# Two-layer long-convolution mixer with dense feed-forward and routed expert blocks

A Trainium2 kernel in Tile, and a series of changes to it. Each change is traced through the code, then its result is given.

Each layer normalises 256 tokens into `n`, transposes them in `to_T`, and runs a mixer whose projections, filter transforms and gated convolutions end in `residual`. Layer 0 is followed by a dense feed-forward, and layer 1 by a routed expert block that accumulates into `h_t` in `scatter`. TensorE runs most fp32 products as three matmuls on high and low parts; VectorE, ScalarE and GpSimd do the elementwise work, and weights stream through the buffers that `Weights` hands out. Filter work is interleaved with the projections by `fill`, which pops one entry of `steps` per call. Tile derives the semaphores and gives each tagged tile one of its pool's slots, for example seven for `big`, three for `mm`, four for `acc` and one for `h_t`.

## The inputs

The reference program's inputs, by name, type and shape:

~~~text
x: float32 [1, 256, 1024]
ln_in_g: float32 [1024]
ln_in_b: float32 [1024]
w_in: float32 [2, 1024, 8192]
conv_a_w: float32 [2, 3, 1024]
conv_h_w: float32 [2, 3, 3072]
conv_h_b: float32 [2, 3072]
flt_w1: float32 [2, 33, 64]
flt_b1: float32 [2, 64]
flt_freq: float32 [2, 64]
flt_w2: float32 [2, 64, 64]
flt_b2: float32 [2, 64]
flt_w3: float32 [2, 64, 2048]
hyena_bias: float32 [2, 1024]
w_a_out: float32 [2, 1024, 1024]
w_h_out: float32 [2, 1024, 1024]
w_o: float32 [2, 1024, 1024]
ln_mix_g: float32 [2, 1024]
ln_mix_b: float32 [2, 1024]
ffn_w1: float32 [1, 1024, 2816]
ffn_w3: float32 [1, 1024, 2816]
ffn_w2: float32 [1, 2816, 1024]
moe_router: float32 [1, 1024, 8]
moe_w1: float32 [1, 8, 1024, 3584]
moe_w3: float32 [1, 8, 1024, 3584]
moe_w2: float32 [1, 8, 3584, 1024]
ln_ffn_g: float32 [2, 1024]
ln_ffn_b: float32 [2, 1024]
~~~

## The kernel

This version passes the check below. Parts that the changes do not touch are left out, as marked.

~~~python
import math
from contextlib import ExitStack
import numpy as np
import concourse.bass as bass
import concourse.tile as tile
from concourse import mybir
from concourse.bass import ds
F32 = mybir.dt.float32
F32R = mybir.dt.float32r
BF16 = mybir.dt.bfloat16
I32 = mybir.dt.int32
U32 = mybir.dt.uint32
AF = mybir.ActivationFunctionType
ALU = mybir.AluOpType
P = 128
S = 256
D = 1024
KT = D // P
DEPTH = 2
N_LN = 1 + 2 * DEPTH
NF = 22
NE = 8
NG = 7
NX = 2
NB = 7
NH = 6
HALF = 1024
CAP = 96
LEAN = {"ranks": (0, 1, 5, 2, 6, 3, 4, 7), "wide": (1, 2, 3, 4), "units": ((0,), (1, 2), (3, 4), (5,), (6, 7))}
FULL = {"ranks": (0, 6, 1, 2, 7, 3, 4, 5), "wide": (0, 1, 2, 3, 4, 5), "units": ((0,), (1, 2), (3, 4), (5,), (6,), (7,))}
ALPHA = (2 * DEPTH) ** 0.25
LN_EPS = 1e-5
MAGIC = 12582912.0
TWO_PI = 2.0 * math.pi
# ... lines 35 to 38 left out
PI_F = float(np.nextafter(np.float32(math.pi), np.float32(0)))
V_LN = 0
V_CAW = V_LN + N_LN * 2 * KT
V_CHW = V_CAW + DEPTH * 3 * 8
V_CHB = V_CHW + DEPTH * 3 * 24
V_BIAS = V_CHB + DEPTH * 24
V_RT = V_BIAS + DEPTH * 8
V_N = V_RT + KT * NE
A_ORDER = [(j, w) for j in range(4) for w in range(3)]
class Weights:
    def __init__(self, tc, nc, wt_pool, hl_pool, nbuf, ahead):
        self.nc, self.hlp = nc, hl_pool
        self.src, self.raw, self.parts = [], {}, {}
        self.nd = self.ns = self.nu = 0
        self.ahead = ahead
        self.tc, self.after = tc, ()
        self.ins = []
        self.halved = ()
        self.whole = None
        self.free = [(lambda: wt_pool.tile([P, 2048], F32, name="wt"), True)] * nbuf
    def extend(self, alloc, n, stays=True):
        new = [lambda t=alloc(): t for _ in range(n)]
        self.free = [(t, stays) for t in new] + self.free
        self.load()
        return new
    def fork(self):
        w = Weights(self.tc, self.nc, None, None, 0, 0)
        w.src, w.raw, w.free = self.src, dict(self.raw), list(self.free)
        w.nd, w.nu, w.whole, w.halved = self.nd, self.nu, self.whole, self.halved
        return w
    def add(self, ap):
        self.src.append(ap)
    def chunk(self, n):
        return self.src[n]() if callable(self.src[n]) else self.src[n]
# ... lines 73 to 86 left out
    def split(self, upto):
        ins = ()
        while self.ns < min(upto, 2 * (len(self.src) if self.whole is None else self.whole)):
# ... lines 90 to 92 left out
            hl = self.hlp.tile([P, 2, HALF], F32R, name="hl", tag="hl")
# ... lines 94 to 107 left out
        return ins
    def behind(self, back=0):
        st = ExitStack()
        for i in self.ins[-1 - back]:
            st.enter_context(self.tc.issue_after(i))
        return st
    def next(self, mixed=False):
        n = self.nu
        self.nu += 1
        def cols(o, w):
            h, o = 2 * n + o // HALF, o % HALF
            self.split((2 * n if mixed else h) + 1 + self.ahead)
            self.parts.pop(2 * n - 1, None)
            if not mixed:
                self.parts.pop(h - 1, None)
            return tuple(p[:, o:o + w] for p in self.parts[h])
        return cols
def whole(W):
    n = W.nu
    W.nu += 1
    W.load(n + 1)
    t, a = W.raw[n]
    def done():
        del W.raw[n]
        if a[1]:
            W.free.append(a)
        W.load()
    return t, done
def hilo(nc, hi, lo, src):
    a = nc.scalar.activation(hi, src, AF.Copy)
    v = nc.vector.tensor_tensor(out=lo, in0=src, in1=hi.bitcast(F32), op=ALU.subtract)
    return a.ins, v.ins
def mm3(nc, out, lhs, rhs, start, stop):
    (ah, al), (bh, bl) = lhs, rhs
    nc.tensor.matmul(out, ah, bh, start=start, stop=False)
    nc.tensor.matmul(out, ah, bl, start=False, stop=False)
    nc.tensor.matmul(out, al, bh, start=False, stop=stop)
def down_order(last):
    if last:
        return [(k, tt, hf) for tt in range(2) for hf in range(2) for k in range(2)]
    return [(k, tt, hf) for k in range(2) for tt in range(2) for hf in range(2)]
def groups(g):
    return [q for q in (2 * g, 2 * g + 1) if q < NG]
NS = (NG + 1) // 2
def add_moe(W, items, up, down):
    prev = None
    def downs(e, g):
        for c in range(2):
            for q in groups(g):
                W.add(down(e, 2 * q + c))
# ... lines 158 to 166 left out
def body(tc, nc, x, vec, rows, fg, winT, zT, fw1, fw2, fb, fw3, w_in, w_ao, w_ho, w_o, w13, w2,
# ... lines 168 to 170 left out
    consts = ctx.enter_context(tc.tile_pool(name="consts", bufs=1))
    hp = ctx.enter_context(tc.tile_pool(name="hp", bufs=1))
    small = ctx.enter_context(tc.tile_pool(name="small", bufs=4))
    psum = ctx.enter_context(tc.tile_pool(name="psum", bufs=1, space=bass.MemoryType.PSUM))
    def mm_bank(shape=(P, 2, 256)):
        t = psum.tile(list(shape), F32, name="mm", tag="mm", bufs=3)
        return t
    def acc_bank(shape=(P, 512)):
        t = psum.tile(list(shape), F32, name="acc", tag="acc", bufs=4)
        return t
    def tp_bank(shape=(P, 4, P)):
        t = psum.tile(list(shape), F32, name="tp", tag="tp", bufs=1)
        return t
    def warm(n, after=None):
        if not n:
            return
        t = mm_bank([P, 4, P])
        with ExitStack() as st:
            if after is not None:
                st.enter_context(tc.issue_after(after.ins))
            for _ in range(n):
                nc.tensor.matmul(t, ones_b, ones_b[:, None, :].to_broadcast([P, 4, P]), start=True, stop=True)
    dctx = ExitStack()
    wts = dctx.enter_context(tc.tile_pool(name="wts", bufs=3, side="right"))
    hls = dctx.enter_context(tc.tile_pool(name="hls", bufs=NH, side="right"))
    big = ctx.enter_context(tc.tile_pool(name="big", bufs=NB))
    mix = ExitStack()
    xp = mix.enter_context(tc.tile_pool(name="xp", bufs=1))
    tmp = mix.enter_context(tc.tile_pool(name="tmp", bufs=10))
    def big8(shape, dt=F32):
        t = big.tile(list(shape), dt, name="big", tag="big")
        return t
    def t2k(shape=(P, 2, 256), dt=F32):
        t = tmp.tile(list(shape), dt, name="t2k", tag="t2k")
        return t
# ... lines 206 to 210 left out
    vec_s = consts.tile([P, V_N], F32)
    id_s = consts.tile([P, P], F32)
    nc.sync.dma_start(id_s, cst[0])
    cst_s = consts.tile([P, 3, P], F32)
    tri_s, ones_s, iota_s = (cst_s[:, q] for q in range(3))
    zT_s = xp.tile([33, S], F32)
    fw1_s = xp.tile([33, DEPTH, 64], F32)
    fw2_s = xp.tile([64, DEPTH, P], F32)
    fb_s = xp.tile([P, DEPTH, 3], F32)
    tri_b = consts.tile([P, P], BF16)
    ones_b = consts.tile([P, P], BF16)
    mhalf = consts.tile([P, 2], F32)
    nc.vector.memset(ones_b, 1.0)
    nc.vector.memset(mhalf, -0.5)
    def ln_g(i):
        return vec_s[:, V_LN + i * 2 * KT:V_LN + i * 2 * KT + KT]
    def ln_b(i):
        return vec_s[:, V_LN + i * 2 * KT + KT:V_LN + (i + 1) * 2 * KT]
    def vcol(base, i):
        return vec_s[:, base + i:base + i + 1]
    W = Weights(tc, nc, wts, hls, 3, NH - 1)
# ... lines 232 to 256 left out
    def of_rank(t, e, *q):
        if e == 0:
            return t[(0, *q)]
        return lambda: t[(ds(order[order["plan"]["ranks"][e]], 1), *q)].rearrange("o p f -> (o p) f")
# ... lines 261 to 269 left out
    ff = xp.tile([P, 2, 4, P], F32R)
    gg = xp.tile([P, 4, 2, P], F32R)
    fl = xp.tile([P, S], F32R)
# ... lines 273 to 275 left out
    def sin_of(ps, l):
        b, which, n = ps[1], ps[2], ps[3]
        a = t2k([n, 256])
        nc.vector.tensor_scalar(out=a, in0=ps[0], scalar1=fb_s[:n, l, which:which + 1],
                                scalar2=fb_s[:n, l, 1:2], op0=ALU.add, op1=ALU.mult)
        q = t2k([n, 256])
        nc.vector.tensor_scalar(out=q, in0=a, scalar1=1.0 / TWO_PI, scalar2=MAGIC, op0=ALU.mult, op1=ALU.add)
        nc.vector.tensor_scalar(out=q, in0=q, scalar1=-MAGIC, scalar2=None, op0=ALU.add)
        for c in (C1, C2, C3):
            nc.vector.scalar_tensor_tensor(out=a, in0=q, scalar=-c, in1=a, op0=ALU.mult, op1=ALU.add)
        last["sin"] = nc.vector.tensor_scalar(out=a, in0=a, scalar1=-PI_F, scalar2=PI_F, op0=ALU.max, op1=ALU.min)
        last["sina"] = nc.scalar.activation(b, a, AF.Sin)
    kern = {}
    def flt_bank(l, shape=(P, 2, 256)):
        return acc_bank(shape) if l == 0 else mm_bank(shape)
    def flt_h(l, which):
# ... lines 292 to 298 left out
        ps = flt_bank(l, [n, S])
        nc.tensor.matmul(ps, lhs, rhs, start=True, stop=True)
        t = xp.tile([n, S], F32, name="fh", tag="fh")
        sin_of((ps, t, 2 * which, n), l)
        if which == 0:
            fs[l, "h"] = t
        else:
            fs[l] = xp.tile([P, S], F32R, name="fr", tag="fr"), fl
            nc.scalar.activation(fs[l][0], t, AF.Copy)
            nc.vector.tensor_tensor(out=fl[:64], in0=t[:64], in1=fs[l][0][:64].bitcast(F32), op=ALU.subtract)
    def flt_load(l, ct):
        if ct < 8:
            wn = tmp.tile([P, S], F32, name="wn", tag="wn", bufs=3)
            nc.sync.dma_start(wn, winT[ct])
            w3 = tmp.tile([P, 2, P], F32, name="w3", tag="w3", bufs=2)
            nc.sync.dma_start(w3, fw3[l, ct])
            fs[l, "w", ct] = wn, w3
    def flt_w(l, ct):
        if (l, "w", ct) in fs:
            wn, w3 = fs.pop((l, "w", ct))
            wr = tmp.tile([P, 2, P], F32R, name="wr", tag="wr", bufs=2)
            with tc.issue_after(last["sina"].ins):
                nc.scalar.activation(wr, w3, AF.Copy)
            nc.vector.tensor_tensor(out=wr[64:], in0=w3[64:], in1=wr[64:].bitcast(F32), op=ALU.subtract)
            fs[l, "p", ct] = wn, wr
            flt_load(l, ct + 2)
    def flt_c(l, ct):
        flt_w(l, ct)
        wn, wr = fs.pop((l, "p", ct))
        ps = flt_bank(l)
        for s in range(2):
            nc.tensor.matmul(ps[:, s], wr[:, s], fs[l][0], start=True, stop=False)
            nc.tensor.matmul(ps[:, s], wr[:, s], fs[l][1], start=False, stop=True)
        if ct != 4 or l == 0:
            flt_w(l, ct + 1)
        hw = t2k()
        nc.vector.tensor_tensor(out=hw, in0=ps, in1=wn[:, None, :].to_broadcast([P, 2, S]), op=ALU.mult)
        ss = small.tile([P, 2], F32, name="ss", tag="ss")
        sd = t2k()
        for s in range(2):
            nc.scalar.activation(sd[:, s], hw[:, s], AF.Square, accum_out=ss[:, s:s + 1])
        rn = small.tile([P, 2], F32, name="rn", tag="rn")
        nc.gpsimd.tensor_scalar(out=rn, in0=ss, scalar1=1e-6, scalar2=None, op0=ALU.add)
        nc.gpsimd.tensor_tensor(out=rn, in0=rn, in1=mhalf, op=ALU.pow)
        for s in range(2):
            nc.scalar.activation(hw[:, s], hw[:, s], AF.Copy, scale=rn[:, s:s + 1])
        nc.gpsimd.memset(hw[:, 1, 0:1], 0.0)
        for s, op in enumerate((ALU.add, ALU.subtract)):
            nc.gpsimd.tensor_tensor(out=sd[:, s], in0=hw[:, 0], in1=hw[:, 1], op=op)
        fs[l, "sd", ct] = sd
    def flt_t(l, ct):
        q = ct // 2
        if ct % 2 == 0:
            fs[l, "k", q] = big8([P, 2, 2, 2, 256], F32R)
        kq = fs[l, "k", q]
        sd = fs.pop((l, "sd", ct))
        tb = acc_bank([P, 2, 2, P]) if l == 0 else tp_bank([P, 2, 2, P])
        for s in range(2):
            for pt in range(2):
                nc.tensor.transpose(tb[:, s, pt], sd[:, s, pt::2], id_s)
        c = slice((ct % 2) * P, (ct % 2 + 1) * P)
        hilo(nc, kq[:, 0, :, :, c], kq[:, 1, :, :, c], tb)
    def flt_d(l, q, later=None):
        half = q // 2
        if q % 2 == 0:
            kern[l, half] = big8([P, 2, 2, 512])
        kk = kern[l, half]
        kq = fs.pop((l, "k", q))
        c = slice((q % 2) * 256, (q % 2 + 1) * 256)
        for re in range(2):
            ps = flt_bank(l)
            for r in range(2):
                q = 2 * r + re
                mm3(nc, ps[:, r], (ff[:, 0, q], ff[:, 1, q]), (kq[:, 0, re, r], kq[:, 1, re, r]), True, True)
            if later is None:
                a, b = t2k([P, 256]), ps[:, 1]
                nc.scalar.activation(a, ps[:, 0], AF.Copy)
            else:
                t = t2k()
                nc.scalar.activation(t, ps, AF.Copy)
                a, b = t[:, 0], t[:, 1]
            def combine(re=re, a=a, b=b):
                nc.vector.tensor_tensor(out=kk[:, re, 0, c], in0=b, in1=a, op=ALU.add)
                nc.vector.tensor_tensor(out=kk[:, re, 1, c], in0=a, in1=b, op=ALU.subtract)
            if later is None:
                combine()
            else:
                later.append(combine)
    fs = {}
    steps = []
    def fill():
        if steps:
            for f, *a in steps.pop(0):
                f(*a)
    h_t = hp.tile([P, 2, D], F32, name="h_t", tag="h_t")
    last = {}
    def stats(t, tt):
        st = small.tile([P, 2, 6], F32, name="st", tag="st")
        for hf in range(2):
            nc.vector.bn_stats(out=st[:, hf], in_=t[:, tt, hf * 512:(hf + 1) * 512])
        mv = small.tile([P, 2], F32, name="mv", tag="mv")
        nc.vector.bn_aggr(out=mv, in_=st)
        rs = small.tile([P, 1], F32, name="rs", tag="rs")
        nc.vector.tensor_scalar(out=rs, in0=mv[:, 1:2], scalar1=LN_EPS, scalar2=None, op0=ALU.add)
        last["pow"] = nc.gpsimd.tensor_tensor(out=rs, in0=rs, in1=mhalf[:, 0:1], op=ALU.pow)
        return mv, rs
    def norm(t, tt):
        mv, rs = stats(t, tt)
        for hf in range(2):
            c = slice(hf * 512, (hf + 1) * 512)
            last["norm"] = nc.vector.tensor_scalar(out=t[:, tt, c], in0=t[:, tt, c], scalar1=mv[:, 0:1], scalar2=rs,
                                                   op0=ALU.subtract, op1=ALU.mult)
    gb = {}
    def load_gb(i):
        t = big8([P, 2, D])
        src = rows[i]
        with tc.issue_after(last["pow"].ins):
            nc.gpsimd.dma_start(t, bass.AP(tensor=src.tensor, offset=src.offset, ap=[[0, P], [D, 2], [1, D]]))
        gb[i] = t
    def h_from_n(i, n, behind):
        g = gb.pop(i)
        with tc.issue_after(behind):
            go = nc.vector.memset(h_t[:, :, 0:1], 0.0)
        with tc.issue_after(go.ins):
            for tt in range(2):
                nc.gpsimd.tensor_tensor(out=h_t[:, tt], in0=n[:, tt], in1=g[:, 0], op=ALU.mult)
                nc.gpsimd.tensor_tensor(out=h_t[:, tt], in0=h_t[:, tt], in1=g[:, 1], op=ALU.add)
    def to_T(i, n, want_parts=True):
        xf = big8([P, KT, S])
        xh = xl = None
        if want_parts:
            xh = hp.tile([P, KT, S], F32R, name="xh", tag="xh")
            xl = hp.tile([P, KT, S], F32R, name="xl", tag="xl")
        tbs = [acc_bank([P, 2, 2, P]) for _ in range(4)]
        for tt in range(2):
            for kp in range(4):
                for k in range(2):
                    kk = 2 * kp + k
                    ins = nc.tensor.transpose(tbs[kp][:, k, tt], n[:, tt, kk * P:(kk + 1) * P], id_s)
            warm((8, 10 if want_parts else 2)[tt], ins)
        for kp in range(4):
            tb = tbs[kp]
            k0 = 2 * kp
            for k in range(2):
                kk = k0 + k
                g, b = ln_g(i)[:, kk:kk + 1], ln_b(i)[:, kk:kk + 1]
                if kp % 2:
                    ev = nc.vector.tensor_scalar(out=xf[:, kk], in0=tb[:, k], scalar1=g, scalar2=b, op0=ALU.mult,
                                                 op1=ALU.add)
                else:
                    ea = nc.scalar.activation(xf[:, kk], tb[:, k], AF.Identity, bias=b, scale=g)
            if want_parts:
                W.after = hilo(nc, xh[:, k0:k0 + 2], xl[:, k0:k0 + 2], xf[:, k0:k0 + 2])
                last["xl"] = W.after[1]
        if not want_parts:
            W.after = ea.ins, ev.ins
        return xf, xh, xl
    def residual(banks):
        r = big8([P, 2, D])
        for tt in range(2):
            for hf in range(2):
                c = slice(hf * 512, (hf + 1) * 512)
                nc.vector.scalar_tensor_tensor(out=r[:, tt, c], in0=h_t[:, tt, c], scalar=ALPHA,
                                               in1=banks[tt][hf], op0=ALU.mult, op1=ALU.add)
            norm(r, tt)
        return r
    def proj(parts, xs):
        xh, xl = xs
        ps = mm_bank()
        for pt in range(2):
            for k in range(KT):
                mm3(nc, ps[:, pt], parts(pt * D + k * P, P), (xh(k), xl(k)), k == 0, k == KT - 1)
        return ps
    def conv_taps(o, src, wbase, pt):
        last["conv"] = nc.vector.scalar_tensor_tensor(out=o[:, pt, 1:], in0=src[:, pt, :S - 1], scalar=vcol(wbase, 3 * pt),
                                       in1=o[:, pt, 1:], op0=ALU.mult, op1=ALU.add)
        nc.vector.scalar_tensor_tensor(out=o[:, pt, :S - 1], in0=src[:, pt, 1:], scalar=vcol(wbase, 3 * pt + 2),
                                       in1=o[:, pt, :S - 1], op0=ALU.mult, op1=ALU.add)
    def conv_h(ps, o, l, ct):
        wb = V_CHW + l * 72 + ct * 3
        for pt in range(2):
            nc.scalar.activation(o[:, pt], ps[:, pt], AF.Identity, bias=vcol(V_CHB, l * 24 + ct + pt),
                                 scale=vcol(wb, 3 * pt + 1))
            conv_taps(o, ps, wb, pt)
    def g_parts(a):
        gh = xp.tile([P, 256], F32R, name="gh", tag="gh", bufs=4)
        gl = xp.tile([P, 256], F32R, name="gl", tag="gl", bufs=4)
        hilo(nc, gh, gl, a)
        return gh, gl
    def mixer(l, xh, xl, n):
        xs = (lambda k: xh[:, k], lambda k: xl[:, k])
        def fill0():
            if l == 0:
                fill()
        z = big8([P, KT, S])
        zp = {}
        def z_parts(j):
            tb = tp_bank([P, 2, 2, P])
            for tt in range(2):
                for c in range(2):
                    nc.tensor.transpose(tb[:, tt, c], z[:, 2 * j + c, tt::2], id_s)
            src = tb.rearrange("p t c q -> p t (c q)")
            half = j // 2
            if j % 2 == 0:
                zp[half] = big8([P, 2, 2, 512], F32R)
            cs = slice((j % 2) * 256, (j % 2 + 1) * 256)
            hilo(nc, zp[half][:, 0, :, cs], zp[half][:, 1, :, cs], src)
        for j in range(4):
            ps = proj(W.next(), xs)
            if l == 0 and j == 2:
                with W.behind():
                    hilo(nc, ff[:, 0], ff[:, 1], fg_raw[:, 0])
                    hilo(nc, gg[:, :, 0], gg[:, :, 1], fg_raw[:, 1])
            v = t2k()
            conv_h(ps, v, l, 2 * j)
            fill0()
            ps = proj(W.next(), xs)
            x1 = t2k()
            conv_h(ps, x1, l, 8 + 2 * j)
            nc.gpsimd.tensor_tensor(out=z[:, 2 * j:2 * j + 2], in0=v, in1=x1, op=ALU.mult)
            if j:
                z_parts(j - 1)
            if j == 2 - l:
                h_from_n(2 * l, n, last["conv"].ins)
            fill0()
        x0 = big8([P, KT, S])
        def x0_chunk(j):
            ps = proj(W.next(), xs)
            conv_h(ps, x0[:, 2 * j:2 * j + 2], l, 16 + 2 * j)
        sp = {}
        def dft_a(half):
            zz = zp[half]
            u = []
            for q in range(4):
                a = acc_bank()
                mm3(nc, a, (ff[:, 0, q], ff[:, 1, q]), (zz[:, 0, q // 2], zz[:, 1, q // 2]), True, True)
                u.append(a)
            sums, diffs = [], []
            for re in range(2):
                a = t2k([P, 512])
                b = t2k([P, 512])
                nc.scalar.activation(a, u[re], AF.Copy)
                nc.vector.tensor_tensor(out=b, in0=u[2 + re], in1=a, op=ALU.add)
                nc.vector.tensor_tensor(out=a, in0=a, in1=u[2 + re], op=ALU.subtract)
# ... lines 543 to 545 left out
        def dft_b(half, q):
            kk = kern[l, half]
            xr, xi = sp[half][q]
            a = t2k([P, 512])
            b = t2k([P, 512])
            nc.vector.tensor_tensor(out=a, in0=xr, in1=kk[:, 0, q], op=ALU.mult)
            nc.vector.tensor_tensor(out=b, in0=xi, in1=kk[:, 1, q], op=ALU.mult)
            nc.vector.tensor_tensor(out=xr, in0=xr, in1=kk[:, 1, q], op=ALU.mult)
            nc.vector.tensor_tensor(out=xi, in0=xi, in1=kk[:, 0, q], op=ALU.mult)
            nc.gpsimd.tensor_tensor(out=a, in0=a, in1=b, op=ALU.subtract)
            nc.gpsimd.tensor_tensor(out=xr, in0=xr, in1=xi, op=ALU.add)
            sp[half][q] = a, xr
        def dft_c(half):
            yh = big8([P, 4, 512], F32R)
            yl = big8([P, 4, 512], F32R)
            for re in range(2):
                a, b = (sp[half][q][re] for q in range(2))
                c = t2k([P, 512])
                nc.gpsimd.tensor_tensor(out=c, in0=a, in1=b, op=ALU.add)
                nc.gpsimd.tensor_tensor(out=a, in0=a, in1=b, op=ALU.subtract)
                hilo(nc, yh[:, re], yl[:, re], c)
                hilo(nc, yh[:, 2 + re], yl[:, 2 + re], a)
            sp[half] = yh, yl
        yhalf = {}
        def idft(half):
            yh, yl = sp.pop(half)
            o = big8([P, 2, 4, S], F32R)
            for cp in range(2):
                t = t2k([P, 2, P, 2])
                for c in range(2):
                    ps = acc_bank([P, 2, 2, P])
                    cs = slice((2 * cp + c) * P, (2 * cp + c + 1) * P)
                    for r in range(2):
                        q = 2 * r
                        nc.tensor.matmul(ps[:, r], yh[:, q, cs], gg[:, q], start=True, stop=False)
                        nc.tensor.matmul(ps[:, r, 0], yl[:, q, cs], gg[:, q, 0], start=False, stop=False)
                        nc.tensor.matmul(ps[:, r, 0], yl[:, q + 1, cs], gg[:, q + 1, 0], start=False, stop=False)
                        nc.tensor.matmul(ps[:, r], yh[:, q + 1, cs], gg[:, q + 1], start=False, stop=True)
                    ct = half * 4 + 2 * cp + c
                    v = t[:, c].rearrange("p m r -> p r m")
# ... lines 586 to 590 left out
                t = t.rearrange("p c m r -> p c (m r)")
                nc.gpsimd.tensor_tensor(out=t, in0=t, in1=x0[:, ct:ct + 2], op=ALU.mult)
                hilo(nc, o[:, 0, 2 * cp:2 * cp + 2], o[:, 1, 2 * cp:2 * cp + 2], t)
            yhalf[half] = o
        yah = {}
        def a_chunk(j, which, st):
            ps = proj(W.next(), xs)
            wb = V_CAW + l * 24 + 2 * j * 3
            if which == 0:
                st["c"] = t2k()
                nc.scalar.activation(st["c"], ps, AF.Copy)
            elif which == 1:
                c = st["c"]
                nc.vector.tensor_tensor(out=c, in0=ps, in1=c, op=ALU.mult)
                o = t2k()
                st["o"] = o
                for pt in range(2):
                    nc.scalar.activation(o[:, pt], c[:, pt], AF.Copy, scale=vcol(wb, 3 * pt + 1))
                    conv_taps(o, c, wb, pt)
            else:
                o = st["o"]
                nc.vector.tensor_tensor(out=o, in0=ps, in1=o, op=ALU.mult)
                if j % 2 == 0:
                    yah[j // 2] = big8([P, 2, 4, S], F32R)
                q = 2 * (j % 2)
                hilo(nc, yah[j // 2][:, 0, q:q + 2], yah[j // 2][:, 1, q:q + 2], o)
        sts = [{} for _ in range(4)]
        chunks = [(x0_chunk, j) for j in range(4)] + [(a_chunk, j, w, sts[j]) for j, w in A_ORDER]
        o = 4 if l == 0 else 1
        after = {1: [(z_parts, 3)]}
        for q, ev in enumerate(([(dft_a, 0)], [(dft_b, 0, 0)], [(dft_b, 0, 1)], [(dft_a, 1), (dft_c, 0)], [(dft_b, 1, 0)],
                                [(dft_b, 1, 1), (idft, 0)], [], [(dft_c, 1)], [], [], [], [(idft, 1)])):
            after[o + q] = after.get(o + q, []) + ev
        for q, (f, *a) in enumerate(chunks):
            f(*a)
            fill0()
            for g, *b in after.get(q, ()):
                g(*b)
        yas = (lambda k: yah[k // 4][:, 0, k % 4], lambda k: yah[k // 4][:, 1, k % 4])
        yhs = (lambda k: yhalf[k // 4][:, 0, k % 4], lambda k: yhalf[k // 4][:, 1, k % 4])
        acc = [[acc_bank() for _ in range(2)] for _ in range(2)]
        def wo(j, m):
            w = W.next(j == 3)
            for k, tt, hf in down_order(j == 3):
                ts = slice(tt * P, (tt + 1) * P)
                mm3(nc, acc[tt][hf], (m[k][0][:, ts], m[k][1][:, ts]),
                    w(k * D + hf * 512, 512), j == 0 and k == 0, j == 3 and k == 1)
        prev = None
        if l == 0:
            with W.behind():
                nc.scalar.activation(tri_b, tri_s, AF.Copy)
            steps.extend([[(flt_h, 1, 0)], [], [(flt_h, 1, 1)], [], [(flt_c, 1, 0)], [(flt_c, 1, 1)]]
                         + [[(flt_t, 1, c - 2), (flt_c, 1, c)] for c in (2, 3)] + [[(flt_t, 1, 2)], [(flt_t, 1, 3), (flt_w, 1, 5)]])
        for j in range(4):
            ps = proj(W.next(), xs)
            ga = t2k()
            nc.scalar.activation(ga, ps, AF.Sigmoid)
            fill0()
            ps = proj(W.next(), yas)
            nc.vector.tensor_tensor(out=ga, in0=ps, in1=ga, op=ALU.mult)
# ... lines 651 to 657 left out
            nc.vector.tensor_tensor(out=ga, in0=ga, in1=gh, op=ALU.add)
            if l == 1 and j == 1:
                W.extend(lambda: big8([P, 2048]), 3)
            if prev is not None:
                wo(j - 1, prev)
# ... lines 663 to 665 left out
    def ffn(xh, xl, n):
        acc = [[acc_bank() for _ in range(2)] for _ in range(2)]
        g = {}
        def up(f):
            w = W.next()
            ps = mm_bank()
            for s in range(2):
                for k in range(KT):
                    mm3(nc, ps[:, s], w(s * D + k * P, P), (xh[:, k], xl[:, k]), k == 0, k == KT - 1)
            a = t2k([P, 256])
            nc.scalar.activation(a, ps[:, 0], AF.Silu)
            last["gate"] = nc.vector.tensor_tensor(out=a, in0=ps[:, 1], in1=a, op=ALU.mult)
            g[f] = g_parts(a)
        def down(i):
            w = W.next(i == NF // 2 - 1)
            gs = g.pop(2 * i), g.pop(2 * i + 1)
            for k, tt, hf in down_order(i == NF // 2 - 1):
                ts = slice(tt * P, (tt + 1) * P)
                mm3(nc, acc[tt][hf], (gs[k][0][:, ts], gs[k][1][:, ts]),
                    w(k * D + hf * 512, 512), i == 0 and k == 0, i == NF // 2 - 1 and k == 1)
        for f in range(NF):
            up(f)
            if f == 2:
                h_from_n(1, n, last["gate"].ins)
            if NF - 9 <= f:
                fill()
            if f >= 2 and f % 2 == 0:
                down(f // 2 - 1)
        down(NF // 2 - 1)
        return acc
    def dump(name, t):
        if name in dbg:
            nc.sync.dma_start(dbg[name], t)
    warm(20)
    for tt in range(2):
        norm(n_t, tt)
    W.after = (last["norm"].ins,)
    W.split(1)
    xf, xh, xl = to_T(0, n_t)
    W.split(2)
    with W.behind():
        flt_h(0, 0)
    W.after = (last["sin"].ins,)
    steps.extend([[], [], [(flt_h, 0, 1)], [(flt_c, 0, 0)], [(flt_c, 0, 1)]])
    for c in range(2, 8):
        steps.append([(flt_t, 0, c - 2), (flt_c, 0, c)] + ([(flt_d, 0, c // 2 - 2)] if c in (4, 6) else []))
    steps.extend([[(flt_t, 0, 6), (flt_d, 0, 2)], [(flt_t, 0, 7)], [(flt_d, 0, 3)]])
    load_gb(0)
    dump("xf0", xf)
    li = 0
    for l in range(DEPTH):
        acc = mixer(l, xh, xl, n_t)
        li += 1
        if l == 1:
            mix.close()
            wts2 = dctx.enter_context(tc.tile_pool(name="wts2", bufs=NX, side="right"))
            W.extend(lambda: wts2.tile([P, 2048], F32, name="wt"), NX)
            W.parts.clear()
            W.extend(lambda: hls.tile([P, 2048], F32, name="wt", tag="hl"), NH)
            W.extend(lambda: big8([P, 2048]), NB - 5)
        else:
            load_gb(li)
        n_t = residual(acc)
        if l == 0:
            later = []
            flt_d(1, 0, later)
            flt_d(1, 1, later)
            xf, xh, xl = to_T(li, n_t)
            with tc.issue_after(W.after[1]):
                for f in later:
                    f()
            flt_c(1, 4)
            flt_c(1, 5)
            dump("xf1", xf)
            steps.extend([[(flt_t, 1, c - 2), (flt_c, 1, c)] for c in (6, 7)]
                         + [[(flt_t, 1, 6)], [(flt_t, 1, 7)]])
            acc = ffn(xh, xl, n_t)
            li += 1
            load_gb(li)
            n_t = residual(acc)
            later = []
            flt_d(1, 2, later)
            flt_d(1, 3, later)
            xf, xh, xl = to_T(li, n_t)
            with tc.issue_after(W.after[1]):
# ... lines 751 to 754 left out
    warm(8)
    xf, _, _ = to_T(li, n_t, want_parts=False)
    def rt(shape, name, dt=F32):
        t = hp.tile(list(shape), dt, name=name, tag=name)
        return t
# ... lines 760 to 770 left out
    hx = hp.tile([P, 2, D], F32, name="xh", tag="xh")
    def turn_back(tt, hf):
        b = acc_bank([P, 4, P])
        for k in range(4):
            nc.tensor.transpose(b[:, k], xf[:, 4 * hf + k, tt * P:(tt + 1) * P], id_s)
        return b.rearrange("p k c -> p (k c)")
    def h_half(tt, hf, bank):
        c = slice(hf * 512, (hf + 1) * 512)
        if tt:
            return nc.vector.tensor_copy(hx[:, tt, c], bank)
        return nc.scalar.activation(hx[:, tt, c], bank, AF.Copy)
    lge = mm_bank([NE, S])
    def logits(hf):
        for k in (4 * hf, 4 * hf + 2, 4 * hf + 1, 4 * hf + 3):
            ins = nc.tensor.matmul(lge, vec_s[:, V_RT + k * NE:V_RT + (k + 1) * NE], xf[:, k], start=k == 0,
                                   stop=k == KT - 1)
        return ins
    with tc.issue_after(logits(0).ins):
        back = [turn_back(tt, 0) for tt in range(2)]
    with ExitStack() as st:
        for q in W.after:
            st.enter_context(tc.issue_after(q))
        for tt in range(2):
            h_half(tt, 0, back[tt])
    ins = logits(1)
    lgs = consts.tile([NE, S], F32, name="lgs", tag="lgs")
    cp = nc.scalar.activation(lgs, lge, AF.Copy)
    lgp = tp_bank([P, 2, NE])
    with tc.issue_after(ins.ins):
        back = [turn_back(0, 1)]
        for tt in range(2):
            ins = nc.tensor.transpose(lgp[:, tt], lgs[:, tt * P:(tt + 1) * P], id_s[:NE, :NE])
    with tc.issue_after(ins.ins):
        back.append(turn_back(1, 1))
    warm(8, ins)
    nc.vector.tensor_copy(lg, lgp)
    for tt in range(2):
# ... lines 808 to 815 left out
    rk = tp_bank([P, 3, NE])
    nc.tensor.matmul(rk[:, 0], tri_b, mask[:, 0], start=True, stop=True)
    nc.tensor.matmul(rk[:, 1], ones_b, mask[:, 0], start=True, stop=False)
    nc.tensor.matmul(rk[:, 1], tri_b, mask[:, 1], start=False, stop=True)
    nc.tensor.matmul(rk[:, 2], ones_b, mask[:, 0], start=True, stop=False)
    warm(6, nc.tensor.matmul(rk[:, 2], ones_b, mask[:, 1], start=False, stop=True))
    nc.vector.scalar_tensor_tensor(out=posm, in0=rk[:, :2], scalar=1.0, in1=mask, op0=ALU.add, op1=ALU.mult)
    nc.vector.tensor_scalar(out=posm, in0=posm, scalar1=-1.0, scalar2=None, op0=ALU.add)
    def moe_pools(stack):
        return {"mo": stack.enter_context(tc.tile_pool(name="mo", bufs=1))}
    def one_hot(pools, cols):
        g = pools["mo"].tile([P, 2, sum(n for _, n in cols)], F32, name="oneh", tag="oneh")
        o = 0
        for col, n in cols:
            for tt in range(2):
                last["oneh"] = nc.vector.tensor_scalar(out=g[:, tt, o:o + n], in0=iota_s[:, :n], scalar1=col(tt), scalar2=None,
                                                       op0=ALU.is_equal)
            o += n
        return g
    def gather(xe, g, half):
        n = g.shape[-1]
        for c in range(2):
            ps = acc_bank([P, 2, n])
            k = 4 * half + 2 * c
            for q in range(2):
                for tt in range(2):
                    nc.tensor.matmul(ps[:, q], hx[:, tt, (k + q) * P:(k + q + 1) * P], g[:, tt], start=tt == 0, stop=tt == 1)
            if c:
                last["xv"] = nc.vector.tensor_copy(xe[:, k:k + 2], ps)
            else:
                last["xa"] = nc.scalar.activation(xe[:, k:k + 2], ps, AF.Copy)
    def new_xe(pools, g):
        return pools["mo"].tile([P, KT, g.shape[-1]], F32, name="xe", tag="xe", bufs=2)
    def slots_T(pools, g):
        n = g.shape[-1]
        tb = tp_bank([P, 2, P])
        for tt in range(2):
            nc.tensor.transpose(tb[:n, tt], g[:, tt], id_s)
        t = pools["mo"].tile([P, 2, P], F32R, name="gt", tag="gt", bufs=2)
        nc.scalar.activation(t[:n], tb[:n], AF.Copy)
        if n > 64:
            nc.scalar.activation(t[CAP:], tb[64:CAP], AF.Copy)
        return t
    def moe_run(pools, W, items, get_x, get_gt, comb_col, hook, wide=lambda e: True):
# ... lines 860 to 869 left out
                def cols(w, b, q4):
                    t, o = (ch[w][b][0], 0) if len(gs) == 2 else (ch[w][0][0], b * n)
                    return t[:, q4 * 512 + o:q4 * 512 + o + n]
# ... lines 873 to 883 left out
        def gate(banks, n):
            a = mo.tile([P, 512], F32, name="act", tag="act", bufs=2)
            nc.scalar.activation(a[:, :n], banks[0][:, :n], AF.Silu)
            nc.vector.tensor_tensor(out=a[:, :n], in0=banks[1][:, :n], in1=a[:, :n], op=ALU.mult)
            if len(banks) < 3:
                return a, None
            b = mo.tile([P, 512], F32, name="act2", tag="act2", bufs=2)
            nc.scalar.activation(b[64:, :n], banks[2][:64, :n], AF.Silu)
            nc.vector.tensor_tensor(out=b[64:, :n], in0=banks[2][64:, :n], in1=b[64:, :n], op=ALU.mult)
            return a, b
        def turn(a, n):
            a, b = a
            m = n // P
            at = mo.tile([P, 4, P], F32, name="at", tag="at", bufs=2)
# ... lines 898 to 903 left out
            bt = mo.tile([P, 4, 64], F32, name="bt", tag="bt", bufs=2)
# ... lines 905 to 909 left out
        def down_proj(e, g, ats, m, between=None):
# ... lines 911 to 935 left out
            if g == NS - 1:
                ya, yb = ybank.pop(e)
                rows = P if wide(e) else 64
                y = mo.tile([P, 2, 512], F32, name="y", tag="y")
# ... lines 940 to 944 left out
                yp = hp.tile([P, 2, 2, 512], F32R, name="xl", tag="xl")
# ... lines 946 to 948 left out
        def scatter():
            while ydone:
                e, rows, yh, yl = ydone.pop()
                gt = get_gt(e)
                for tt in range(2):
                    for hf in range(2):
                        c = slice(hf * 512, (hf + 1) * 512)
                        ps = mm_bank([P, 512])
                        nc.tensor.matmul(ps, gt[:rows, tt], yh[:, hf], start=True, stop=False)
                        nc.tensor.matmul(ps, gt[:rows, tt], yl[:, hf], start=False, stop=True)
                        nc.vector.scalar_tensor_tensor(out=h_t[:, tt, c], in0=ps, scalar=comb_col(tt, e),
                                                       in1=h_t[:, tt, c], op0=ALU.mult, op1=ALU.add)
# ... lines 961 to 976 left out
    first = {"mo": mctx.enter_context(tc.tile_pool(name="mo0", bufs=1))}
    def mt(shape, name, dt=F32, pool=first):
        return pool["mo"].tile(list(shape), dt, name=name, tag=name)
# ... lines 980 to 993 left out
    def without(name, n, keep0):
        cap = mt([P, NE], f"cap{name}")
        nc.vector.tensor_scalar(out=cap, in0=keys, scalar1=vs[:, n:n + 1], scalar2=float(CAP - 64), op0=ALU.is_ge, op1=ALU.mult)
        if not keep0:
            nc.vector.memset(cap[:, 0:1], 0.0)
        rest = mt([P, NE], f"rest{name}")
        nc.vector.scalar_tensor_tensor(out=rest, in0=cnt, scalar=-64.0, in1=cap, op0=ALU.add, op1=ALU.subtract)
        cmax, cmi = mt([P, 1], f"cmax{name}"), mt([P, 1], f"cmi{name}", I32)
        nc.vector.reduce_max(out=cmax, in_=rest, axis=mybir.AxisListType.X)
        nc.vector.tensor_scalar(out=cmax, in0=cmax, scalar1=0.0, scalar2=None, op0=ALU.max)
        nc.vector.tensor_copy(cmi, cmax)
        return cap, nc.values_load(cmi[0:1, 0:1], min_val=0, max_val=S)
# ... lines 1006 to 1017 left out
        def wide(e):
            return ranks[e] in plan["wide"]
        def slots(e):
            return CAP if wide(e) else 64
        def unit_of(e):
            return next(u for u in units if e in u)
        def hand_out(u, g, x):
            o = 0
            for e in u:
                oneh[e], xes[e] = g[:, :, o:o + slots(e)], x[:, :, o:o + slots(e)]
                o += slots(e)
# ... lines 1029 to 1066 left out
    def over(pools, bufs, cap, begin):
        with ExitStack() as octx:
            opos = octx.enter_context(tc.tile_pool(name="opos", bufs=1))
            cols = [opos.tile([P, 2, NE], F32, name=f"rot{q}") for q in range(2)]
# ... lines 1071 to 1074 left out
            with tc.For_i(0, NE, 1) as ei:
                OW = Weights(tc, nc, None, None, 0, 0)
# ... lines 1077 to 1087 left out
                for t in cols:
                    r = opos.tile([P, 2, NE], F32, name="rot", tag="rot")
# ... lines 1090 to 1117 left out
_ARGS = ["x", "vec", "rows", "fg", "winT", "zT", "fw1", "fw2", "fb", "fw3", "w_in", "w_ao", "w_ho", "w_o",
         "w13", "w2", "m13", "m2", "cst"]
def _constants():
# ... lines 1121 to 1137 left out
    return {"zT": z.T.copy(), "winT": win.T.reshape(8, P, S).copy(), "fg": fg.astype(f32),
            "cst": np.stack([np.eye(P), np.triu(np.ones((P, P)), 1), np.ones((P, P)),
                             np.tile(np.arange(P), (P, 1))]).astype(f32)}
# ... lines 1141 to 1143 left out
    def cols(v, k):
        return v.reshape(-1, k, P).transpose(2, 0, 1).reshape(P, -1)
# ... lines 1146 to 1172 left out
def kernel(**inputs):
# ... lines 1174 to 1178 left out
    for name in _ARGS:
        v = lay[name]
        arrays[f"in_{name}_dram"] = v
        args[name] = nc.dram_tensor(f"in_{name}_dram", v.shape, mybir.dt.from_np(v.dtype),
                                    kind="ExternalInput").ap()
    args["out"] = nc.dram_tensor("out_0_dram", (2, P, D), F32, kind="ExternalOutput").ap()
# ... lines 1185 to 1189 left out
~~~

## The check

Each version is built for the chip and then run in the instruction-level simulator with its race detector on. The run must end, and the outputs must be finite and agree with the reference within bounds. A version can fail by a data race (a PSUM bank conflict among them), a semaphore race, a deadlock, NaN or inf, wrong values, a read of memory that it has not written, or a refusal by the build. The simulator fills memory that was never written with NaN and refuses most reads of bytes that still belong to an earlier tile. Tile gives a tile its slot at its first write; tiles of one tag take their slots in the order in which the code first writes them, while other ready work may be reordered; a deadlock over slots is found when the kernel is built.

## Change 1, to the kernel above

~~~diff
--- before.py
+++ after.py
@@ -415,12 +415,12 @@
         with tc.issue_after(last["pow"].ins):
             nc.gpsimd.dma_start(t, bass.AP(tensor=src.tensor, offset=src.offset, ap=[[0, P], [D, 2], [1, D]]))
         gb[i] = t
-    def h_from_n(i, n, behind):
-        g = gb.pop(i)
+    def h_from_n(i, n, behind, tts=(0, 1)):
+        g = gb.pop(i) if 1 in tts else gb[i]
         with tc.issue_after(behind):
-            go = nc.vector.memset(h_t[:, :, 0:1], 0.0)
+            go = nc.vector.memset(h_t[:, tts[0]:tts[-1] + 1, 0:1], 0.0)
         with tc.issue_after(go.ins):
-            for tt in range(2):
+            for tt in tts:
                 nc.gpsimd.tensor_tensor(out=h_t[:, tt], in0=n[:, tt], in1=g[:, 0], op=ALU.mult)
                 nc.gpsimd.tensor_tensor(out=h_t[:, tt], in0=h_t[:, tt], in1=g[:, 1], op=ALU.add)
     def to_T(i, n, want_parts=True):
@@ -518,7 +518,7 @@
             nc.gpsimd.tensor_tensor(out=z[:, 2 * j:2 * j + 2], in0=v, in1=x1, op=ALU.mult)
             if j:
                 z_parts(j - 1)
-            if j == 2 - l:
+            if l == 1 and j == 1:
                 h_from_n(2 * l, n, last["conv"].ins)
             fill0()
         x0 = big8([P, KT, S])
@@ -609,7 +609,7 @@
                     conv_taps(o, c, wb, pt)
             else:
                 o = st["o"]
-                nc.vector.tensor_tensor(out=o, in0=ps, in1=o, op=ALU.mult)
+                last["ac"] = nc.vector.tensor_tensor(out=o, in0=ps, in1=o, op=ALU.mult)
                 if j % 2 == 0:
                     yah[j // 2] = big8([P, 2, 4, S], F32R)
                 q = 2 * (j % 2)
@@ -626,6 +626,8 @@
             fill0()
             for g, *b in after.get(q, ()):
                 g(*b)
+            if l == 0 and q == 3:
+                h_from_n(0, n, last["conv"].ins)
         yas = (lambda k: yah[k // 4][:, 0, k % 4], lambda k: yah[k // 4][:, 1, k % 4])
         yhs = (lambda k: yhalf[k // 4][:, 0, k % 4], lambda k: yhalf[k // 4][:, 1, k % 4])
         acc = [[acc_bank() for _ in range(2)] for _ in range(2)]
~~~

The change moves layer 0's whole `h_from_n` call from the `z` loop to a point after the fourth `x0_chunk`. Two things are to be checked: whether the `big` tiles first written up to that point can all get slots while `n` and `gb[0]` are still to be read, and whether `last["conv"]` then names an instruction that the `h_t` memset can follow without a cyclic wait.

Eight `fill0` calls in the `z` loop reach `flt_d(0, 0)`. Its matmuls drain `kq[0]` into `acc` banks, and `kern[0, 0]` takes that slot. With `n`, whose layer-0 binding is not printed, counted as a `big` tile, the seven are then `n`, `gb[0]`, `z`, `zp[0]`, `zp[1]`, `kern[0, 0]` and `kq[1]`. `flt_t(0, 3)` and `flt_d(0, 1)` need no new `big` tile and nothing from `x0`, and `flt_t(0, 4)`, which waits for `kq[2]` ahead of that `flt_d`, holds one of the four `acc` banks, so `kq[1]` drains and `x0` takes its slot. Counting `z` as live throughout, `kq[2]` must wait for `n` or `gb[0]`.

After chunk 3, `last["conv"]` is VectorE's tap of `x0_chunk(3)` for `pt` 1. It needs weights, `x0`, which has its slot, and an `mm` bank. `flt_bank` uses `acc` in layer 0, so here the three `mm` banks serve only projections, and `conv_h` empties them. The tap reads no `kq`, `n`, `gb[0]` or `h_t`.

The memset follows the tap. GpSimd's products overwrite the memset's column, so they come behind it, and they complete both halves of `h_t` ahead of `residual`. `n` and `gb[0]` then give two slots, for `kq[2]` and `kq[3]`. `kern[0, 1]` takes `kq[2]`'s after `flt_d(0, 2)`'s matmuls. No wait closes on itself.

Verdict: it passes the check.

Result: the version passed the check.

## Change 2, on top of change 1

~~~diff
--- before.py
+++ after.py
@@ -609,7 +609,7 @@
                     conv_taps(o, c, wb, pt)
             else:
                 o = st["o"]
-                last["ac"] = nc.vector.tensor_tensor(out=o, in0=ps, in1=o, op=ALU.mult)
+                nc.vector.tensor_tensor(out=o, in0=ps, in1=o, op=ALU.mult)
                 if j % 2 == 0:
                     yah[j // 2] = big8([P, 2, 4, S], F32R)
                 q = 2 * (j % 2)
@@ -626,8 +626,6 @@
             fill0()
             for g, *b in after.get(q, ()):
                 g(*b)
-            if l == 0 and q == 3:
-                h_from_n(0, n, last["conv"].ins)
         yas = (lambda k: yah[k // 4][:, 0, k % 4], lambda k: yah[k // 4][:, 1, k % 4])
         yhs = (lambda k: yhalf[k // 4][:, 0, k % 4], lambda k: yhalf[k // 4][:, 1, k % 4])
         acc = [[acc_bank() for _ in range(2)] for _ in range(2)]
~~~

The change removes the layer-0 call of `h_from_n` and the recording of `last["ac"]`, leaving only the layer-1 call inside the mixer. Two things are to be checked: whether the `big` slot of the tile left in `gb[0]` is released for later tiles, and whether `h_t` has been written with layer 0's values by the time `residual` reads it.

`load_gb(0)` takes a `big` tile, writes it by `nc.gpsimd.dma_start` and stores it in `gb[0]`. The only printed reader of such a tile is `h_from_n`, through `gb.pop(i)`. The remaining printed calls pass 2, in the mixer under `l == 1 and j == 1`, and 1, in `ffn` at `f == 2`. The tile of `gb[0]` therefore has one accessor, its DMA. A slot is released after a tile's accessors and a Python dictionary entry is not one, so the slot comes back when the DMA is done. The first place holds.

`h_t` is allocated once, and its printed writers are `h_from_n` and `scatter`. In layer 0 the sequence is `mixer`, `load_gb(1)`, `residual(acc)`, and then `ffn`. The mixer's only call is guarded by `l == 1`, so no instruction has written `h_t` when `residual` issues `scalar_tensor_tensor` with `in0=h_t[:, tt, c]`.

That first VectorE read covers columns 0 to 511 of token half 0, and none of those bytes has a writer. The earliest writer, `h_from_n(1, n, last["gate"].ins)`, comes in the following `ffn`. The read finds unwritten memory.

Verdict: it reads memory that it has not written, or goes out of bounds.

Result: the version read memory that it had not written, or went out of bounds.

~~~text
RuntimeError: Attempt to read data for sbuf tensor h_t_119 (id: 24) accessed memory that's uninitialized
~~~

## Change 3, to the kernel above

~~~diff
--- before.py
+++ after.py
@@ -415,6 +415,17 @@
         with tc.issue_after(last["pow"].ins):
             nc.gpsimd.dma_start(t, bass.AP(tensor=src.tensor, offset=src.offset, ap=[[0, P], [D, 2], [1, D]]))
         gb[i] = t
+    def diag(i):
+        t = big8([P, 2, KT, P])
+        for q, v in enumerate((ln_g(i), ln_b(i))):
+            nc.gpsimd.tensor_tensor(out=t[:, q], in0=v[:, :, None].to_broadcast([P, KT, P]),
+                                    in1=id_s[:, None, :].to_broadcast([P, KT, P]), op=ALU.mult)
+        return t
+    def row_banks(t, q):
+        banks = [acc_bank([P, 4, P]) for _ in range(2)]
+        for hf in range(2):
+            nc.tensor.matmul(banks[hf], ones_s, t[:, q, 4 * hf:4 * hf + 4], start=True, stop=True)
+        return [b.rearrange("p k c -> p (k c)") for b in banks]
     def h_from_n(i, n, behind):
         g = gb.pop(i)
         with tc.issue_after(behind):
@@ -726,6 +737,8 @@
         else:
             load_gb(li)
         n_t = residual(acc)
+        if l == 1:
+            W.extend(lambda: hp.tile([P, 2048], F32, name="h_t", tag="h_t"), 1, False)
         if l == 0:
             later = []
             flt_d(1, 0, later)
~~~

The change defines helpers `diag` and `row_banks`, which no printed line calls, and lends `W` a non-staying weight buffer of tag `h_t` after the layer-1 residual. Two things are to be checked: whether the lent buffer's weights are consumed before any later tile of that tag is first written, and whether no instruction, `scatter`'s included, touches the earlier `h_t` tile once the buffer's load takes its slot.

`diag` and `row_banks` allocate only inside their bodies, so without a call they take no `big` or `acc` slot. The lent entry carries `stays` false: `done` in `whole` deletes `W.raw[n]` and appends the entry to `W.free` only if `a[1]` is true. The buffer therefore carries one chunk, and no printed line first writes another `h_t` tile behind it. The first place holds.

The earlier tile comes from `h_t = hp.tile([P, 2, D], F32, name="h_t", tag="h_t")`, and `hp` has `bufs=1`. Its accessors do not end with the layer-1 `residual`: `scatter` names the same `h_t` as `out` and `in1` in four `scalar_tensor_tensor` operations per expert. The single slot is released only behind the last of them.

`extend` puts the lent entry first in `self.free` and calls `self.load()`, so an expert weight DMA is what needs that slot. With 1 of 1 slots taken, the DMA waits for the last `scatter`. The scatter of the expert that owns the chunk waits for `ydone`, which waits for that expert's matmuls, and these wait for the DMA. Whichever expert it is, the circle is closed and the build stops in a deadlock.

Verdict: it deadlocks.

Result: the version deadlocked.

~~~text
DeadlockException: Deadlock detected!
Tile h_t_8732 (needed by I-8733, InstDMACopy from kernel.py::84) is waiting for a slot of tag 'h_t' (without tag= or offset=, a tile's tag is its name) of pool 'hp' (bufs=1); all of that tag's slots are held by h_t_119.
If the tiles on a line above must be live at the same time, raise bufs= for their tag or give some of them another tag.
  line 1198, in kernel: with tile.TileContext(nc) as tc:
~~~
